# A change to a kernel

A Trainium2 kernel in raw Bass for eight cores. Each change is traced through the code before it is run; then its result is given, and at the end why.

## The inputs

From the reference program:

~~~python
D_MODEL = 1024
BATCH = 8
SEQ = 2048
DEPTH = 1
GRID_W = 64
CTX_LEN = 256
CONV_W = 512
CONV_K = 3
N_HEADS = 8
N_KV_HEADS = 2
HEAD_DIM = 64
ATT_W = N_HEADS * HEAD_DIM
KV_W = N_KV_HEADS * HEAD_DIM
WINDOW = 128
BLOCK = 128
ROPE_BASE = 10000.0
N_GROUPS = 4
EXPERTS_PER_GROUP = 8
N_EXPERTS = N_GROUPS * EXPERTS_PER_GROUP
TOP_K = 2
EXPERT_FF = 256
N_MOD = 6
NORM_EPS = 1e-6
NEG_INF = -1e30
IN_SIZES = (CONV_W, CONV_W, CONV_W, ATT_W, KV_W, KV_W, D_MODEL, D_MODEL)
IN_COLS = sum(IN_SIZES)
KV_OFF = 3 * CONV_W + ATT_W
kernel_name = 'hybrid_shortconv_swa_hmoe_dit_block'
def setup_inputs(seed: int = 0) -> dict:
    key = jax.random.key(seed)
    ks = jax.random.split(key, 24)
    f32 = jnp.float32
    D = D_MODEL
    def nrm(k, shape, scale):
        return jax.random.normal(k, shape, f32) * scale
    return {
        'x': nrm(ks[0], (BATCH, SEQ, D), 1.0),
        'c': nrm(ks[1], (BATCH, D), 1.0),
        'ctx': nrm(ks[2], (BATCH, CTX_LEN, D), 1.0),
        'c_ctx': nrm(ks[3], (D,), 1.0),
        'w_ada': nrm(ks[4], (DEPTH, D, N_MOD * D), 0.5 * D ** -0.5),
        'b_ada': nrm(ks[5], (DEPTH, N_MOD * D), 0.02),
        'norm1_g': 1.0 + nrm(ks[6], (DEPTH, D), 0.01),
        'w_in': nrm(ks[7], (DEPTH, D, IN_COLS), D ** -0.5),
        'w_conv': nrm(ks[8], (DEPTH, CONV_K, CONV_W), CONV_K ** -0.5),
        'b_conv': nrm(ks[9], (DEPTH, CONV_W), 0.02),
        'w_a': nrm(ks[10], (DEPTH, CONV_W, D), CONV_W ** -0.5),
        'w_b': nrm(ks[11], (DEPTH, ATT_W, D), ATT_W ** -0.5),
        'sink': nrm(ks[12], (DEPTH, N_HEADS), 0.5),
        'w_o': nrm(ks[13], (DEPTH, D, D), D ** -0.5),
        'norm2_g': 1.0 + nrm(ks[14], (DEPTH, D), 0.01),
        'w_group': nrm(ks[15], (DEPTH, D, N_GROUPS), D ** -0.5),
        'b_group': nrm(ks[16], (DEPTH, N_GROUPS), 0.01),
        'w_router': nrm(ks[17], (DEPTH, D, N_EXPERTS), D ** -0.5),
        'b_router': nrm(ks[18], (DEPTH, N_EXPERTS), 0.01),
        'w_up': nrm(ks[19], (DEPTH, N_EXPERTS, D, 2 * EXPERT_FF), D ** -0.5),
        'w_down': nrm(ks[20], (DEPTH, N_EXPERTS, EXPERT_FF, D), EXPERT_FF ** -0.5),
        'final_g': 1.0 + nrm(ks[21], (D,), 0.01),
    }
~~~

## The kernel

This version passes the check below. Parts that the changes do not touch are left out, as marked.

~~~python
import heapq
from contextlib import ExitStack
import numpy as np
import concourse.bass as bass
import concourse.bacc as bacc
import concourse.mybir as mybir
from concourse.bass_utils import run_bass_kernel_spmd
F32 = mybir.dt.float32
BF16 = mybir.dt.bfloat16
F16 = mybir.dt.float16
I32 = mybir.dt.int32
ALU = mybir.AluOpType
AF = mybir.ActivationFunctionType
AX = mybir.AxisListType
L = 2048
CTX = 256
D = 1024
NE = 32
BIG = 1.0e30
CAP = 256
# ... lines 21 to 30 stand in the diff
GSC = 2048.0
# ... lines 32 to 37 stand in the diff
        self.nc = nc
        self.stack = stack
# ... lines 40 to 50 stand in the diff
        if key not in self.dsems:
            self.dsems[key] = self.stack.enter_context(self.nc.semaphore("dsem_%d" % len(self.dsems)))
        return self.dsems[key]
# ... lines 54 to 79 left out
        for s_, k_ in [tuple(d) for d in a.ap][1:]:
# ... lines 81 to 88 left out
    def op(self, eng, fn, reads=(), writes=(), dma=None, cost=None, fast=False):
        oid = len(self.ops)
        deps = set()
        rd, wr = [], []
        for a in reads:
            k, c = self._where(a)
            if k is not None and k[0] == "psum":
                wr.append((k, c))
            else:
# ... lines 98 to 142 stand in the diff
        n = len(ops)
        cuts, join = self.region
        lo, hi = cuts[0], cuts[-1]
# ... lines 146 to 150 left out
        st = self._run(list(range(lo)), window, lat, None)
# ... lines 152 to 158 left out
        self.ops = [ops[i] for i in order]
        for o in self.ops:
            o["deps"] = set(pos[d] for d in o["deps"])
# ... lines 162 to 167 stand in the diff
        inside = set(ids)
        for i in ids:
            o = ops[i]
            left[i] = 0
            at[i] = 0.0
            for d in o["deps"]:
                if d in inside:
                    left[i] += 1
                    succ[d].append(i)
                elif st is not None:
                    at[i] = max(at[i], ops[d]["end"] + lat)
# ... lines 179 to 185 stand in the diff
        where = {i: k for k, i in enumerate(ids)}
        done = [False] * n
# ... lines 188 to 194 stand in the diff
                if left[s_] == 0:
                    heapq.heappush(ev, (at[s_], 0, s_))
# ... lines 197 to 201 left out
        def advance(t):
            nonlocal tprev
            while tprev < t - 1e-9:
                rt = rates(tprev)
                nxt = t
                for r in rings:
                    q = rings[r][0]
                    if q and r in rt:
                        nxt = min(nxt, tprev + q[0][1] / rt[r])
                    elif q:
                        nxt = min(nxt, max(q[0][2], tprev + 1e-6))
                dt = nxt - tprev
                tprev = nxt
# ... lines 215 to 220 left out
        def next_dma(t):
            best = None
            rt = rates(t)
            for r in rings:
                q = rings[r][0]
                if q:
                    c = t + q[0][1] / rt[r] if r in rt else q[0][2]
                    best = c if best is None else min(best, c)
            return best
# ... lines 230 to 236 stand in the diff
                t = nd
            t = max(t, tprev)
# ... lines 239 to 243 left out
            for e in self.ENGS:
                if free[e] > t + 1e-9 or not ready[e]:
                    continue
                if where[ready[e][0]] > oldest + window:
                    continue
# ... lines 249 to 256 stand in the diff
                    oldest += 1
                heapq.heappush(ev, (free[e], 1, i))
                if o["dma"] is not None:
                    rings[e][0].append([i, max(cd, 0.02), t + ce + 1.0])
# ... lines 261 to 266 stand in the diff
        ops = self.ops
        for o in ops:
            for d in o["deps"]:
# ... lines 270 to 277 left out
        lo, hi = cuts[0], cuts[-1]
# ... lines 279 to 294 left out
        for i, o in enumerate(ops):
# ... lines 296 to 312 left out
            for k, v in need.items():
# ... lines 314 to 316 left out
                waits.append((k, v))
            prog[e][sum(1 for c in cuts if i >= c)].append((waits, o))
# ... lines 319 to 326 left out
        with nc.Block() as block:
            for e in self.ENGS:
                parts = prog[e]
                fin = final if e == "sp" else []
                def body(eng, parts=parts, fin=fin, e=e):
                    def emit_ops(lst):
                        for waits, o in lst:
                            for k, v in waits:
                                eng.wait_ge(sems[k], v)
# ... lines 336 to 339 left out
                    def emit_region(j):
                        v_ = eng.value_load(self.flags[j], min_val=0, max_val=1)
                        with eng.If(v_ > 0):
                            emit_ops(parts[j + 1])
                            if e == "pool":
                                for k, v in rfinal[j]:
                                    eng.wait_ge(sems[k], v)
# ... lines 347 to 352 left out
                    for k, v in fin:
                        eng.wait_ge(sems[k], v)
# ... lines 355 to 357 left out
    ts = float(sum(c for c, _ in side)) or 1.0
# ... lines 359 to 369 left out
def build_program():
    nc = bacc.Bacc("TRN2", target_bir_lowering=False)
    def DIN(n, s):
        return nc.dram_tensor(n, list(s), F32, kind="ExternalInput").ap()
# ... lines 374 to 376 left out
    wsl_d = DIN("wsl", [8, 128, 4096]); wkv_d = DIN("wkv", [128, 2048])
# ... lines 378 to 384 left out
    wbf_d = nc.dram_tensor("wbf", [NPRE, 128, 6144], BF16).ap()
    hd_d = nc.dram_tensor("hd", [L, D], BF16).ap()
    yd_d = nc.dram_tensor("yd", [2 * L, D], BF16).ap()
    out_d = nc.dram_tensor("out", [L, D], F32, kind="ExternalOutput").ap()
    with ExitStack() as st:
        sb = st.enter_context(nc.sbuf_tensor("sb", [128, SBW], F32))
        ps = [st.enter_context(nc.psum_tensor("ps%d" % i, [128, 512], F32)) for i in range(8)]
        S = Sched(nc, st)
        def view(off, n, dt=F32):
            assert off % 4 == 0
            if dt in (BF16, F16):
                return sb[:, off // 4:(off + 2 * n) // 4].bitcast(dt)
            v = sb[:, off // 4:off // 4 + n]
            return v if dt == F32 else v.bitcast(dt)
# ... lines 399 to 404 left out
        def const(n, dt=F32):
            es = 2 if dt in (BF16, F16) else 4
            return view(alloc(n * es), n, dt)
# ... lines 408 to 410 left out
        wrt = const(288, BF16).rearrange("p (k n) -> p k n", n=36); brtb = const(36)
        ones1 = const(128, BF16); g12 = const(32).rearrange("p (k t) -> p k t", t=16)
        gpa = const(96, F16).rearrange("p (a k t) -> p a k t", k=2, t=16)
# ... lines 414 to 420 stand in the diff
        QO0 = alloc(16384)
        QO = [view(QO0 + c * 4096, 2048, BF16).rearrange("p (j n) -> p j n", n=512) for c in range(4)]
        UC0 = alloc(16400)
        UC = view(UC0, 8200, BF16).rearrange("p (j n) -> p j n", n=2050)
        UCf = view(UC0, 4100).rearrange("p (j n) -> p j n", n=1025)
        Z1 = alloc(4608)
# ... lines 427 to 437 left out
        W1 = alloc(65536)
# ... lines 439 to 442 left out
        xn = [view(T0 + 10240 + i * 2048, 1024, BF16) for i in range(2)]
# ... lines 444 to 455 left out
        def slotf(i):
            return view(wbytes[i], 4096, BF16)
        cxw = [slot(0), slot(1)]
        mod1 = view(wbytes[2], 4096).rearrange("p (a n) -> p a n", n=1024)
# ... lines 460 to 467 left out
        xs = [view(M0 + i * 4096, 1024) for i in range(4)] + [view(P0 + i * 4096, 1024) for i in range(2)]
# ... lines 469 to 471 left out
        HX = HT0 + 32768
# ... lines 473 to 492 left out
        def gdma(out, in_, key, reads=(), also=()):
            S.op("pool", lambda e: e.dma_start(out=out, in_=in_), reads=reads, writes=[out] + list(also), dma=key, cost=nbytes(out) / 340e3)
        def sdma(out, in_, key, reads=(), also=()):
            S.op("sp", lambda e: e.dma_start(out=out, in_=in_), reads=reads, writes=[out] + list(also), dma=key, cost=nbytes(out) / 300e3)
# ... lines 497 to 509 left out
        def act(out, in_, func, scale=1.0, extra=(), accum=None):
            w = [out] + ([accum] if accum is not None else [])
            if accum is None:
                S.op("act", lambda e: e.activation(out=out, in_=in_, func=func, scale=scale), reads=[in_] + list(extra), writes=w)
            else:
                S.op("act", lambda e: e.activation(out=out, in_=in_, func=func, accum_out=accum), reads=[in_], writes=w)
        def tt(out, a, b, op, eng="dve"):
            S.op(eng, lambda e: e.tensor_tensor(out=out, in0=a, in1=b, op=op), reads=[a, b], writes=[out])
        def ttb(out, a, b, op, rd):
            S.op("dve", lambda e: e.tensor_tensor(out=out, in0=a, in1=b, op=op), reads=rd, writes=[out])
        def ts(out, a, s1, s2, o0, o1=None, rd=(), eng="dve"):
            if o1 is None:
                S.op(eng, lambda e: e.tensor_scalar(out=out, in0=a, scalar1=s1, scalar2=None, op0=o0), reads=[a] + list(rd), writes=[out])
            else:
                S.op(eng, lambda e: e.tensor_scalar(out=out, in0=a, scalar1=s1, scalar2=s2, op0=o0, op1=o1), reads=[a] + list(rd), writes=[out])
        def stt(out, a, s, b, o0, o1, rd=(), eng="dve"):
            S.op(eng, lambda e: e.scalar_tensor_tensor(out=out, in0=a, scalar=s, in1=b, op0=o0, op1=o1), reads=[a, b] + list(rd), writes=[out])
        def cpy(out, a, eng="dve"):
            S.op(eng, lambda e: e.tensor_copy(out=out, in_=a), reads=[a], writes=[out], fast=a.dtype == BF16)
# ... lines 529 to 539 left out
        sdma(ccs, cc_d, "c_cc")
        sdma(esb, sink_d.partition_broadcast(128), "c_sink")
        sdma(badab, bada1_d, "c_bada")
# ... lines 543 to 556 stand in the diff
        def pre_step():
            h = _ph[0]
            if h >= 4 * NPRE:
                return
# ... lines 561 to 567 stand in the diff
                out.append(s_)
                for _ in range((i + 1) * k // len(lst) - i * k // len(lst)):
                    out.append((0.0, pre_step))
# ... lines 571 to 576 left out
        gdma(kvw.rearrange("p k n -> p (k n)"), wkv_d, "c_kv")
        gdma(slotf(1), wsl_d[1], ("w", 1))
        gdma(pmb, pm_d, "c_pm")
# ... lines 580 to 586 stand in the diff
            gdma(wrt.rearrange("p k n -> p (k n)"), wrt_d, "c_wrt", [("xl", 17)])
            gdma(rb, rb_d, "c_rb", [("xl", 17)])
# ... lines 589 to 593 left out
        for o in (64, 129):
            v_ = Vx[:, :, o:o + 1]
# ... lines 596 to 615 left out
        def rs_a(rs, s_):
            ts(rs, s_, 1.0 / D, 1e-6, ALU.mult, ALU.add)
            act(rs, rs, AF.Sqrt)
        def n1_apply(t):
# ... lines 620 to 626 stand in the diff
            psb = b_[:, :].bitcast(BF16)
            x2 = xn[t % 2]
            def fn(e):
# ... lines 630 to 633 left out
            S.op("pe", fn, reads=[x2, identb], writes=[b_[:]], cost=0.8)
            return b_
        def n1_copy(t, b_):
# ... lines 637 to 643 stand in the diff
        def n1_step(t):
            def f():
                n1_sq(t)
                rs_a(rstd[:, t:t + 1], ss[:, t:t + 1])
                recip(rstd[:, t:t + 1], rstd[:, t:t + 1])
                n1_copy(t, n1_apply(t))
            return f
        def cx_step(c, j):
            def f():
                w_ = cxw[j // 2]; jj = j % 2
                bA = bank("main"); bB = bank("main")
                mm(bA[:], [(bA[:], w_[:, k, 2 * jj * 128:(2 * jj + 1) * 128], HT[c][:, k, :], k == 0, k == 7) for k in range(8)],
                   [w_[:, :, 2 * jj * 128:(2 * jj + 1) * 128], HT[c]])
                mm(bB[:], [(bB[:], w_[:, k, (2 * jj + 1) * 128:(2 * jj + 2) * 128], HT[c][:, k, :], k == 0, k == 7) for k in range(8)],
                   [w_[:, :, (2 * jj + 1) * 128:(2 * jj + 2) * 128], HT[c]])
                act(tmpA[j % 2], bA[:], AF.Copy)
                tt(UC[:, j, 1 + c * 512:1 + (c + 1) * 512], bB[:], tmpA[j % 2], ALU.mult)
# ... lines 661 to 676 left out
        def v_step(tiles):
            def f():
# ... lines 679 to 686 left out
                src = bV[:, 0:n * 128].rearrange("p (t v d) -> p t v d", v=2, d=64)
# ... lines 688 to 693 left out
        for pc in (0, 2049):
            v_ = UC[:, :, pc:pc + 1]
            S.op("dve", lambda e, v_=v_: e.memset(v_, 0.0), writes=[v_])
        for c in range(4):
# ... lines 698 to 704 stand in the diff
                late_loads3()
        bK = bank("main")
        mm(bK[:], [(bK[:, 0:256], kvw[:, k, 0:128], HT[4][:, k, :], k == 0, k == 7) for k in range(8)], [kvw[:, :, 0:128], HT[4]])
# ... lines 708 to 718 left out
            def f():
                mod2_load(n)
                w2 = wsb[n % 2 if n < 6 else 2]
                w_ = w2.rearrange("p (k n) -> p k n", n=512)
                b_ = bank("misc")
                lst = []
                for j in range(4):
                    for k in range(8):
                        lst.append((b_[:, j:j + 1], w_[:, k, j * 128:(j + 1) * 128], scb1[:, k:k + 1], k == 0, k == 7))
                mm(b_[:], lst, [w2, scb1])
                tt(mod2T[:, n * 4:(n + 1) * 4], b_[:, 0:4], b2T[:, n * 4:(n + 1) * 4], ALU.add)
            return f
        def expand(vecT, dst, scale=1.0):
# ... lines 732 to 748 left out
        def b_step(c, j):
            def f():
                i = _cv[0] % 2
# ... lines 752 to 758 stand in the diff
                mm(b_[:], [(b_[:], bw[:, k, j * 128:(j + 1) * 128], HT[c][:, k, :], k == 0, k == 7) for k in range(8)],
                   [bw[:, :, j * 128:(j + 1) * 128], HT[c]])
                tt(UC[:, j, o0:o0 + 512], b_[:], t_, ALU.mult)
# ... lines 762 to 775 left out
        def sc_step(pair, i):
            def f():
                bs_, lst, rd = [], [], []
# ... lines 779 to 822 left out
            def f():
                ot = otm[n % 2]
                b_ = bank("misc")
                psb = b_[:, :].bitcast(BF16)
                S.op("pe", lambda e: [e.transpose(psb[:, j * 128:(j + 1) * 128], ot[:, j * 128:(j + 1) * 128], identb) for j in range(4)][-1],
                     reads=[ot, identb], writes=[b_[:]], cost=0.4)
                act(QO[n // 4][:, :, (n % 4) * 128:(n % 4 + 1) * 128], psb[:, 0:512].rearrange("p (j n) -> p j n", n=128), AF.Copy)
# ... lines 830 to 839 left out
        main = []
        for i, s_ in enumerate(qs + bs):
# ... lines 842 to 847 left out
            def f():
                h, k2 = divmod(q, 4)
                s_ = wst[q % 2]
                gdma(s_, wo_d[h, :, k2 * 1024:(k2 + 1) * 1024], ("wst", q % 2))
                g_ = G1[:, h * 512:(h + 1) * 512]
                ttb(wov[h][:, 2 * k2:2 * k2 + 2, :], s_.rearrange("p (k n) -> p k n", n=512), g_.unsqueeze(1).to_broadcast([128, 2, 512]), ALU.mult, [s_, g_])
# ... lines 854 to 876 left out
            def f():
                c, i = divmod(t, 4)
                for h in range(2):
                    b_ = bank("main")
                    m_ = mT[c % 2][:, :, i * 128:(i + 1) * 128]
                    mm(b_[:], [(b_[:], m_[:, k, :], wov[h][:, k, :], k == 0, k == 7) for k in range(8)], [m_, wov[h]])
                    xv = x1t(t)[:, 2 * h:2 * h + 2, :]
                    tt(xv, xv, q4(b_[:]), ALU.add)
                act(q4(junkw), x1t(t), AF.Square, accum=ss2[:, t:t + 1])
            return f
        def rstd2_step(t0, n):
            def f():
                r_ = rstd2[:, t0:t0 + n]
                rs_a(r_, ss2[:, t0:t0 + n])
                recip(r_, r_)
# ... lines 892 to 894 left out
        def n2_apply(t):
            def f():
# ... lines 897 to 903 stand in the diff
                b_ = bank("misc")
                psb = b_[:, :].bitcast(BF16)
                x2 = xhb(t)
                def fn(e):
                    ins = None
                    for k in range(8):
                        ins = e.transpose(psb[:, k * 128:(k + 1) * 128], x2[:, k * 128:(k + 1) * 128], identb)
                    return ins
                S.op("pe", fn, reads=[x2, identb], writes=[b_[:]], cost=0.8)
                act(hTt[t % 2], psb.rearrange("p (k n) -> p k n", n=128), AF.Copy)
            return f
        def n2_route(t):
            def f():
                b_ = bank("misc")
                mm(b_[:], [(b_[:, 0:36], hTt[t % 2][:, k, :], wrt[:, k, :], k == 0, k == 7) for k in range(8)], [hTt[t % 2], wrt])
                tt(lg[:, t, :], b_[:, 0:36], brtb, ALU.add)
            return f
        def n2_steps(c):
            ts_ = list(range(4 * c, 4 * c + 4))
            out = [(0.5, rstd2_step(4 * c, 4))]
            for i in range(6):
                if i < 4:
                    out.append((2.0, n2_apply(ts_[i])))
                if 1 <= i <= 4:
                    out.append((1.0, n2_tr(ts_[i - 1])))
# ... lines 929 to 937 stand in the diff
        assert NI == NBLK
        blk_of = [n if k == "s" else NE + n for k, n in items]
        ring = [view(W1 + i * 12288, 6144, BF16) for i in range(NRING)]
        wuv = [r[:, 0:4096].rearrange("p (k n) -> p k n", n=512) for r in ring]
        wdv = [r[:, 4096:6144].rearrange("p (f n) -> p f n", n=1024) for r in ring]
        def W(i, after=(), part=None):
            kind, n = items[i]
            r_ = ring[i % NRING]
            if kind == "s":
                if n in pre:
                    if part == 1:
                        return
                    S.op("pool", lambda e: e.dma_start(out=r_, in_=wbf_d[pre[n]]), reads=[("wbf", 4 * pre[n] + p) for p in range(4)] + list(after), writes=[r_],
                         dma=("wr", i % NRING), cost=4.8)
# ... lines 952 to 956 left out
            else:
                def fn(e):
# ... lines 959 to 962 left out
        i32r = rc[:, 0:32]; thr7 = rc[:, 32:39]; tokc = rc[:, 57:89].rearrange("p (k t) -> p k t", t=16)
# ... lines 964 to 966 left out
        Kh = [view(R0 + k * 1024, 512, BF16).rearrange("p (t n) -> p t n", n=32) for k in range(2)]
# ... lines 968 to 973 left out
        OB = view(R0 + 5760, 1024, F16).rearrange("p (t k n) -> p t k n", k=2, n=128)
# ... lines 975 to 978 left out
        def red(out, a, op, cost=0.6):
            S.op("dve", lambda e: e.tensor_reduce(out=out, in_=a, axis=AX.X, op=op), reads=[a], writes=[out], cost=cost)
        def argmax_onehot(src, tmp, oh_, m_, x_, nt, ncol):
            bc = lambda a: a.unsqueeze(2).to_broadcast([128, nt, ncol])
            io = i32r[:, 0:ncol].unsqueeze(1).to_broadcast([128, nt, ncol])
# ... lines 984 to 988 left out
        def route_steps(c):
            tl = slice(4 * c, 4 * c + 4)
            smc = lambda a: sm[:, a, tl]
            def pick():
# ... lines 993 to 995 left out
                ttb(gsh[:, tl, :], lgg, smc(0).unsqueeze(2).to_broadcast([128, 4, 4]), ALU.subtract, [lgg, smc(0)])
                ts(gtm[:, 1], gtm[:, 1], BIG, -BIG, ALU.mult, ALU.add)
                ttb(ml.rearrange("p t (g n) -> p t g n", n=8), lge.rearrange("p t (g n) -> p t g n", n=8),
# ... lines 999 to 1004 stand in the diff
                bR = bank("main")
                o4 = bR[:, 0:128].rearrange("p (t n) -> p t n", n=32)
# ... lines 1007 to 1011 left out
                mm(bR[:], lst, [rb, ones1, r_M[:, 0:4 * c + 4, :]])
                for k in range(2):
# ... lines 1014 to 1020 stand in the diff
                    ttb(OB[:, :, k, 32:128].rearrange("p t (a n) -> p t a n", n=32), Kh[k][:, tl, :].unsqueeze(2).to_broadcast([128, 4, 3, 32]),
                        g_.unsqueeze(3).to_broadcast([128, 4, 3, 32]), ALU.mult, [Kh[k][:, tl, :], g_])
            def table(cols, start, stop, bk=None):
                def f():
                    tb_ = bk or tbank
                    for t in range(4):
                        for k in range(2):
                            ring_ = ohA if c < 3 else ohB
                            o_ = ring_[_oh[0] % len(ring_)]
# ... lines 1030 to 1092 left out
        OV0 = OB0 + 8192
        YL0 = M0 + 8192
        H30 = HT0 + 24576
        Q30 = QO0 + 12288
        def transposed(tbk, m, o, b_, more=None):
# ... lines 1098 to 1103 left out
            return b_[:, 0:256].rearrange("p (s n) -> p s n", n=128)
        def slot_rows(ab, n, ro, to, o):
            v_ = view(o, 2 * n).rearrange("p (s n) -> p s n", n=n)
# ... lines 1107 to 1118 stand in the diff
            stt(m_, m_, 1.0 / GSC, ab[:, :, 2 * n:3 * n], ALU.mult, ALU.add)
            stt(go, m_, 1.0 / GSC, ab[:, :, n:2 * n], ALU.mult, ALU.add)
        slot_rows(transposed(tbank, NE, H30, bank("misc")), NE, rowi[0], toki[0], H30 + 1024)
# ... lines 1122 to 1139 left out
        OB15 = view(Z1 + 4224, 480, BF16).rearrange("p (i n) -> p i n", n=NDYN)
        OBV15 = view(Z1 + 5184, 1920, F16).rearrange("p (i n) -> p i n", n=4 * NDYN)
# ... lines 1142 to 1153 left out
        def over_b():
# ... lines 1155 to 1163 left out
            stt(blk, rkf[:, 0, :], 0.5, blk, ALU.is_gt, ALU.mult)
            ts(blk, blk, -1.0, None, ALU.add)
# ... lines 1166 to 1172 stand in the diff
                    in1=g_.unsqueeze(3).to_broadcast([128, 16, 3, NDYN]), op=ALU.mult), reads=[OB15[:, ks, :], g_], writes=[OBV15[:, ks, NDYN:4 * NDYN]], cost=0.9)
        def over_c(q):
            def f():
                for i in range(8 * q, 8 * q + 8):
                    o_ = ohC[_oh[0] % 4]
                    _oh[0] += 1
                    r_ = rkf[:, 1, i:i + 1]
                    S.op("dve", lambda e, o_=o_, r_=r_: e.tensor_scalar(out=o_, in0=i256, scalar1=r_, scalar2=None, op0=ALU.is_equal),
                         reads=[rb, r_], writes=[o_], cost=0.22)
                    mm(bO[:], [(bO[0:4 * NDYN, 0:256], OBV15[:, i, :], o_, i == 0, i == 31)], [o_, OBV15[:, i, :]])
            return f
        over_at = {0: [over_a], 1: [over_b]}
        for q in range(4):
            over_at[2 + q // 2] = over_at.get(2 + q // 2, []) + [over_c(q)]
        def over_d():
            ab = transposed(bO, 4 * NDYN, OV0 + 1280, bO)
            slot_rows(ab, NDYN, rowi[1], toki[1], OV0 + 2304)
            slot_gates(ab, NDYN, gslot[1], OV0 + 2304)
        over_at[3].append(over_d)
# ... lines 1192 to 1203 stand in the diff
                x_ = XG[(i % 4) * 2 + s]
                kd, n = items[i]
                ix = toki[0 if kd == "s" else 1][:, s, n:n + 1]
# ... lines 1207 to 1209 left out
        def T(i):
            for s in range(2):
                x_ = XG[(i % 4) * 2 + s]
                psb = ps[s][:, :].bitcast(BF16)
                def fn(e, x_=x_, psb=psb):
# ... lines 1215 to 1231 left out
        def F(i):
            r = i % NRING
            S.op("dve", lambda e: e.tensor_tensor(out=wdv[r], in0=wdv[r], in1=G2b.unsqueeze(1).to_broadcast([128, 2, 1024]), op=ALU.mult),
                 reads=[wdv[r], G2b, toki[0]], writes=[wdv[r]], cost=1.2)
# ... lines 1236 to 1242 stand in the diff
                    w_ = wdv[r][:, :, h * 512:(h + 1) * 512]
# ... lines 1244 to 1249 stand in the diff
                kd, n = items[i]
                ix = rowi[0 if kd == "s" else 1][:, s, n:n + 1]
                S.op("pool", lambda e, q=q, ix=ix: e.indirect_dma_start(
                    out=yd_d, out_offset=bass.IndirectOffsetOnAxis(ap=ix, axis=0),
                    in_=YB[q], in_offset=None, bounds_check=2 * L - 1, oob_is_err=False),
                    reads=[YB[q], ix], writes=[("yd", i, s)], dma=("YB", q), cost=0.8 if items[i][0] == "s" else 0.05)
        G(0)
        G(1)
        W(4, [toki[0]])
        G(2)
# ... lines 1260 to 1267 stand in the diff
                    T(i + 1)
                if i < hi:
# ... lines 1270 to 1278 stand in the diff
                    sdma(FGt, fg_d.partition_broadcast(128), 'c_fg')
                if i + 5 < hi:
# ... lines 1281 to 1290 stand in the diff
            for i in range(i0, min(i0 + NRING, i1)):
                W(i)
                if i < i0 + 4:
# ... lines 1294 to 1323 stand in the diff
            rs_a(r_, ss3[:, t0:t1])
            recip(r_, r_)
# ... lines 1326 to 1379 left out
    return np.ascontiguousarray(np.concatenate([a, b], axis=2))
def _route_consts():
    rc = np.zeros((128, NRC), dtype=np.float32)
# ... lines 1383 to 1389 stand in the diff
    rc[:, 121:136] = np.arange(NDYN)
    rc[:, 136:183] = np.arange(NBLK)
    rb = np.zeros((128, 432), dtype=np.float32)
# ... lines 1393 to 1411 left out
    rc, rb = _route_consts()
# ... lines 1413 to 1436 left out
    res = run_bass_kernel_spmd(nc, in_maps, core_ids=list(range(8)))
    return np.stack([np.asarray(res.results[b]["out"], dtype=np.float32) for b in range(8)], axis=0)
~~~

## The check

Each version is built for the chip and then run in the instruction-level simulator with its race detector on. The run must end, and the outputs must be finite and agree with the reference within bounds. A version can fail by a data race, a semaphore race, a deadlock, NaN or inf, wrong values, a read of memory that it has not written, or a refusal by the build. The simulator fills memory that was never written with NaN and refuses most reads of bytes that still belong to an earlier tile.

## Change 1, to the kernel above

~~~diff
--- before.py
+++ after.py
@@ -21,10 +21,12 @@
 NDYN = 15
 KDYN = 2
 KREG = (2, 5, NDYN)
-NPRE = 18
+NPRE = 21
+XC = 8
+PX = [18, 20]
 PRED = 3
-PREC = 4.1
-PREK = (14, 16, 16, 16, 10)
+PREC = 3.3
+PREK = (14, 16, 16, 16, 12)
 NBLK = NE + NDYN
 NRING = 6
 OOBV = 1 << 20
@@ -32,6 +34,59 @@
 NRC = 352
 SBW = 53200
 WINDOW = 300
+class Track:
+    def __init__(self):
+        self.lw = np.full(SBW, -1, dtype=np.int64)
+        self.rids, self.rcells = [], []
+        self.rlo = np.zeros(1 << 15, dtype=np.int64)
+        self.rhi = np.full(1 << 15, -1, dtype=np.int64)
+        self.res = {}
+    def copy(self):
+        t = Track()
+        t.lw = self.lw.copy()
+        t.rids, t.rcells = list(self.rids), list(self.rcells)
+        t.rlo, t.rhi = self.rlo.copy(), self.rhi.copy()
+        t.res = {k: [v[0], list(v[1])] for k, v in self.res.items()}
+        return t
+    def deps(self, deps, rd, wr):
+        for k, c in rd:
+            if k is None:
+                deps.update(np.unique(self.lw[c]).tolist())
+            else:
+                st = self.res.get(k)
+                if st is not None and st[0] is not None:
+                    deps.add(st[0])
+        for k, c in wr:
+            if k is None:
+                deps.update(np.unique(self.lw[c]).tolist())
+                m = len(self.rids)
+                for j in np.nonzero((self.rlo[:m] <= c[-1]) & (self.rhi[:m] >= c[0]))[0]:
+                    hit = np.isin(self.rcells[j], c, assume_unique=True)
+                    if hit.any():
+                        deps.add(self.rids[j])
+                        left = self.rcells[j][~hit]
+                        self.rcells[j] = left
+                        self.rlo[j], self.rhi[j] = (left[0], left[-1]) if len(left) else (0, -1)
+            else:
+                st = self.res.get(k)
+                if st is not None:
+                    if st[0] is not None:
+                        deps.add(st[0])
+                    deps.update(st[1])
+    def note(self, oid, rd, wr):
+        for k, c in rd:
+            if k is None:
+                j = len(self.rids)
+                self.rids.append(oid)
+                self.rcells.append(c)
+                self.rlo[j], self.rhi[j] = c[0], c[-1]
+            else:
+                self.res.setdefault(k, [None, []])[1].append(oid)
+        for k, c in wr:
+            if k is None:
+                self.lw[c] = oid
+            else:
+                self.res[k] = [oid, []]
 class Sched:
     ENGS = ("pe", "act", "dve", "pool", "sp")
     def __init__(self, nc, stack):
@@ -40,11 +95,7 @@
         self.ops = []
         self.esem = {e: stack.enter_context(nc.semaphore("sem_" + e)) for e in self.ENGS}
         self.dsems = {}
-        self.lw = np.full(SBW, -1, dtype=np.int64)
-        self.rids, self.rcells = [], []
-        self.rlo = np.zeros(1 << 15, dtype=np.int64)
-        self.rhi = np.full(1 << 15, -1, dtype=np.int64)
-        self.res = {}
+        self.trackers = [Track()]
         self.cache = {}
         self.region = None
     def _dsem(self, key):
@@ -98,45 +149,13 @@
                 rd.append((k, c))
         for a in writes:
             wr.append(self._where(a))
-        for k, c in rd:
-            if k is None:
-                deps.update(np.unique(self.lw[c]).tolist())
-            else:
-                st = self.res.get(k)
-                if st is not None and st[0] is not None:
-                    deps.add(st[0])
-        for k, c in wr:
-            if k is None:
-                deps.update(np.unique(self.lw[c]).tolist())
-                m = len(self.rids)
-                for j in np.nonzero((self.rlo[:m] <= c[-1]) & (self.rhi[:m] >= c[0]))[0]:
-                    hit = np.isin(self.rcells[j], c, assume_unique=True)
-                    if hit.any():
-                        deps.add(self.rids[j])
-                        left = self.rcells[j][~hit]
-                        self.rcells[j] = left
-                        self.rlo[j], self.rhi[j] = (left[0], left[-1]) if len(left) else (0, -1)
-            else:
-                st = self.res.get(k)
-                if st is not None:
-                    if st[0] is not None:
-                        deps.add(st[0])
-                    deps.update(st[1])
+        for tr in self.trackers:
+            tr.deps(deps, rd, wr)
         deps.discard(-1)
-        self.ops.append(dict(eng=eng, fn=fn, deps=deps, dma=dma, sig=False, cost=self._cost(eng, writes, dma, cost, fast)))
-        for k, c in rd:
-            if k is None:
-                j = len(self.rids)
-                self.rids.append(oid)
-                self.rcells.append(c)
-                self.rlo[j], self.rhi[j] = c[0], c[-1]
-            else:
-                self.res.setdefault(k, [None, []])[1].append(oid)
-        for k, c in wr:
-            if k is None:
-                self.lw[c] = oid
-            else:
-                self.res[k] = [oid, []]
+        two = eng == "dve" and sum(1 for k, c in rd if k is None and len(c) >= 64) >= 2
+        self.ops.append(dict(two=two, eng=eng, fn=fn, deps=deps, dma=dma, sig=False, cost=self._cost(eng, writes, dma, cost, fast)))
+        for tr in self.trackers:
+            tr.note(oid, rd, wr)
         return oid
     def order(self, window, lat=0.15):
         ops = self.ops
@@ -162,6 +181,8 @@
     def _run(self, ids, window, lat, st):
         ops = self.ops
         n = len(ids)
+        if st is not None:
+            st["out"] = []
         succ = {i: [] for i in ids}
         left = {}
         at = {}
@@ -179,7 +200,7 @@
         ready = {e: [] for e in self.ENGS}
         ev = []
         if st is None:
-            st = dict(free={e: 0.0 for e in self.ENGS}, rings={"pool": [[], 0.8], "sp": [[], 0.2]}, t=0.0, out=[])
+            st = dict(free={e: 0.0 for e in self.ENGS}, rings={"pool": [[], 0.8], "sp": [[], 0.2]}, t=0.0, out=[], pb=0.0)
         free, rings, out = st["free"], st["rings"], st["out"]
         tprev = st["t"]
         oldest = 0
@@ -188,7 +209,7 @@
         def finish(i, end):
             o = ops[i]
             o["end"] = end
-            for s_ in succ[i]:
+            for s_ in succ.get(i, ()):
                 same = ops[s_]["eng"] == o["eng"] and o["dma"] is None
                 at[s_] = max(at[s_], end + (0.02 if same else lat))
                 left[s_] -= 1
@@ -230,7 +251,10 @@
         for i in ids:
             if left[i] == 0:
                 heapq.heappush(ev, (at[i], 0, i))
+        keep = None
         while len(out) < n or any(rings[r][0] for r in rings):
+            if len(out) == n and keep is None:
+                keep = (tprev, {r: [list(q) for q in rings[r][0]] for r in rings})
             nd = next_dma(tprev)
             t = ev[0][0] if ev else nd
             if nd is not None and nd < t:
@@ -249,8 +273,12 @@
                 i = heapq.heappop(ready[e])
                 o = ops[i]
                 ce, cd = o["cost"]
+                if o["two"]:
+                    ce += max(0.0, st["pb"] - t)
                 o["t"] = t
                 free[e] = t + ce
+                if e == "pool" and o["dma"] is None:
+                    st["pb"] = t + ce
                 out.append(i)
                 done[where[i]] = True
                 while oldest < n and done[oldest]:
@@ -261,6 +289,10 @@
                 else:
                     finish(i, t + ce)
         assert len(out) == n
+        if keep is not None:
+            tprev = keep[0]
+            for r in rings:
+                rings[r][0] = keep[1][r]
         st["t"] = tprev
         return st
     def emit(self):
@@ -414,7 +446,7 @@
         gslot = [const(2 * n_).rearrange("p (s n) -> p s n", n=n_) for n_ in (NE, NDYN)]
         rowi = [const(2 * n_, I32).rearrange("p (s n) -> p s n", n=n_) for n_ in (NE, NDYN)]
         toki = [const(2 * n_, I32).rearrange("p (s n) -> p s n", n=n_) for n_ in (NE, NDYN)]
-        eidi = const(2 * NDYN, I32); dsm = const(16); rb = const(432, BF16)
+        eidi = const(2 * NDYN, I32); dsm = const(16); tks = const(32).rearrange("p (k t) -> p k t", t=16); rb = const(432, BF16)
         HT0 = alloc(36864)
         HT = [view(HT0 + c * 8192, 4096, BF16).rearrange("p (k n) -> p k n", n=512) for c in range(4)]
         HT.append(view(HT0 + 32768, 2048, BF16).rearrange("p (k n) -> p k n", n=256))
@@ -543,14 +575,17 @@
         sdma(ngt, ng1_d, "c_ng1")
         def x_load(t):
             src = x_d[t * 128:(t + 1) * 128, :] if t < 16 else ctx_d[(t - 16) * 128:(t - 15) * 128, :]
-            sdma(xs[t % 6], src, ("xs", t % 6), also=[("xl", t)])
+            if t < 6:
+                sdma(xs[t % 6], src, ("xs", t % 6), also=[("xl", t)])
+            else:
+                gdma(xs[t % 6], src, ("xsg", t % 6), also=[("xl", t)])
         for t in range(6):
             x_load(t)
         sdma(identf, id_d, "c_idf")
         sdma(wcs, wc_d, "c_wc"); sdma(bcs, bc_d, "c_bc")
         sdma(b2T, bada2_d, "c_b2"); sdma(ng2T, ng2_d, "c_ng2")
         sdma(brtb, brt_d.partition_broadcast(128), "c_brt")
-        pre = {e_: i_ for i_, e_ in enumerate(list(range(6, 16)) + list(range(17, 32, 2)))}
+        pre = {e_: i_ for i_, e_ in enumerate(list(range(6, 18)) + list(range(19, 32, 2))+PX)}
         assert len(pre) == NPRE
         _ph = [0]
         prel = sorted(pre)
@@ -561,7 +596,7 @@
             _ph[0] += 1
             q, p = divmod(h, 4)
             o_ = wbf_d[q, p * 32:(p + 1) * 32, :]; i_ = wex_d[prel[q], p * 32:(p + 1) * 32, :]
-            S.op("pool", lambda e: e.dma_start(out=o_, in_=i_), reads=[("wbf", h - PRED)] if h >= PRED else [("xl", 17)], writes=[("wbf", h)], dma=("wbf", h % PRED), cost=PREC)
+            S.op("pool", lambda e: e.dma_start(out=o_, in_=i_), reads=[("wbf", h - PRED)] if h >= PRED else [("xl", XC)], writes=[("wbf", h)], dma=("wbf", h % PRED), cost=PREC)
         def mix(lst, k):
             out = []
             for i, s_ in enumerate(lst):
@@ -580,7 +615,7 @@
         def late_loads():
             gdma(C2, c2_d, "c_c2", [("xl", 5)]); gdma(S2, s2_d, "c_s2", [("xl", 5)])
         def late_loads2():
-            gdma(slotf(6), wsl_d[2], ("w", 6), [("xl", 13)])
+            gdma(slotf(6), wsl_d[2], ("w", 6), [("xl", 11)])
         def late_loads3():
             gdma(slotf(7), wsl_d[3], ("w", 7), [("xl", 17)])
             gdma(m01, m01_d, "c_m01", [("xl", 17)])
@@ -620,7 +655,7 @@
             c = 0 if t < 16 else 1
             x_ = xs[t % 6]
             stt(x_, x_, rstd[:, t:t + 1], mod1[:, 2 * c + 1, :], ALU.mult, ALU.mult, rd=[rstd[:, t:t + 1]])
-            tt(xn[t % 2], x_, mod1[:, 2 * c, :], ALU.add, eng="pool" if t % 3 == 2 else "dve")
+            tt(xn[t % 2], x_, mod1[:, 2 * c, :], ALU.add)
             if t + 6 < 18:
                 x_load(t + 6)
             b_ = bank("misc")
@@ -637,7 +672,7 @@
             src = b_[:, :].bitcast(BF16).rearrange("p (k n) -> p k n", n=128)
             cc_, tc = (t // 4, t % 4) if t < 16 else (4, t - 16)
             dst = HT[cc_][:, :, tc * 128:(tc + 1) * 128]
-            if t % 2 == 0:
+            if t % 4 != 3:
                 act(dst, src, AF.Copy)
             else:
                 cpy(dst, src)
@@ -698,7 +733,12 @@
             main = [(3.4, cx_step(c, j)) for j in range(4)]
             main += [(1.9, proj_step(kvw[:, :, 0:128], c, kT[:, c * 512:(c + 1) * 512])), (1.7, v_step(range(4 * c, 4 * c + 4)))]
             nxt = range(4 * c + 4, 4 * c + 8) if c < 3 else range(16, 18)
-            weave(main, [(1.0, n1_step(t)) for t in nxt])
+            n1s = []
+            for t in nxt:
+                n1s.append((1.0, n1_step(t)))
+                if t >= XC:
+                    n1s.append((0.0, pre_step))
+            weave(main, n1s)
             if c == 1:
                 late_loads2()
             if c == 2:
@@ -752,7 +792,9 @@
                 _cv[0] += 1
                 t_ = cvt[i]
                 o0 = c * 512
-                ts(t_, UC[:, j, o0:o0 + 512], wcs[:, j * 3:j * 3 + 1], bcs[:, j:j + 1], ALU.mult, ALU.add, rd=[wcs, bcs])
+                u_ = UC[:, j, o0:o0 + 512]
+                S.op("act", lambda e: e.activation(out=t_, in_=u_, func=AF.Identity, bias=bcs[:, j:j + 1], scale=wcs[:, j * 3:j * 3 + 1]),
+                     reads=[u_, wcs, bcs], writes=[t_])
                 stt(t_, UC[:, j, o0 + 1:o0 + 513], wcs[:, j * 3 + 1:j * 3 + 2], t_, ALU.mult, ALU.add, rd=[wcs])
                 stt(t_, UC[:, j, o0 + 2:o0 + 514], wcs[:, j * 3 + 2:j * 3 + 3], t_, ALU.mult, ALU.add, rd=[wcs])
                 b_ = bank("main")
@@ -897,7 +939,8 @@
                 xb = xhb(t)
                 stt(q4(t1f), x1t(t), rstd2[:, t:t + 1], q4(A2b), ALU.mult, ALU.mult, rd=[rstd2[:, t:t + 1]])
                 tt(xb, t1f, B2b, ALU.add)
-                S.op("pool", lambda e: e.dma_start(out=hd_d[t * 128:(t + 1) * 128, :], in_=xb), reads=[xb], writes=[("hd", t)], dma=("hd", t % 4), cost=0.9)
+                hd_ = hd_d[(t // 2) * 256:(t // 2 + 1) * 256, :].rearrange("(p k) n -> p k n", k=2)[:, t % 2, :]
+                S.op("pool", lambda e: e.dma_start(out=hd_, in_=xb), reads=[xb], writes=[("hd", t)], dma=("hd", t % 4), cost=0.9)
             return f
         def n2_tr(t):
             def f():
@@ -929,9 +972,10 @@
                 if i >= 2:
                     out.append((0.5, n2_route(ts_[i - 2])))
             return out
-        items = [("s", e_) for e_ in range(NE)]
+        items = [("s", e_) for e_ in range(NE) if e_ % 8 != 7]
         for k_ in range(KDYN):
             items.insert(12 + k_ * 20 // KDYN, ("d", k_))
+        items += [("s", e_) for e_ in (7, 15, 23, 31)]
         NA = len(items)
         items += [("d", k) for k in range(KDYN, NDYN)]
         NI = len(items)
@@ -999,6 +1043,11 @@
                     gtm[:, 1].unsqueeze(3).to_broadcast([128, 4, 4, 8]), ALU.add, [lge, gtm[:, 1]])
                 argmax_onehot(ml, tmp, Kh[0][:, tl, :], smc(2), smc(3), 4, 32)
                 stt(ml, Kh[0][:, tl, :], -BIG, ml, ALU.mult, ALU.add)
+                k8 = Kh[0][:, tl, :].rearrange("p t (g n) -> p t g n", n=8)[:, :, :, 7]
+                sg = smc(9)
+                S.op("dve", lambda e: e.tensor_reduce(out=sg, in_=k8, axis=AX.X, op=ALU.add), reads=[k8], writes=[sg], cost=0.2)
+                ts(sg, sg, -2.0, 1.0, ALU.mult, ALU.add)
+                ttb(tks[:, :, tl], tokc[:, :, tl], sg.unsqueeze(1).to_broadcast([128, 2, 4]), ALU.mult, [tokc[:, :, tl], sg])
                 argmax_onehot(ml, tmp, Kh[1][:, tl, :], smc(4), smc(5), 4, 32)
                 tt(r_M[:, tl, :], Kh[0][:, tl, :], Kh[1][:, tl, :], ALU.add)
             def rank():
@@ -1014,7 +1063,7 @@
                     tmp = tm32[1 + k]
                     ttb(tmp, o4, Kh[k][:, tl, :], ALU.mult, [bR[:], Kh[k][:, tl, :]])
                     red(rk[:, k, tl], tmp, ALU.add, 0.25)
-                    ttb(OB[:, :, k, 0:32], Kh[k][:, tl, :], tokc[:, k, tl].unsqueeze(2).to_broadcast([128, 4, 32]), ALU.mult, [Kh[k][:, tl, :], tokc])
+                    ttb(OB[:, :, k, 0:32], Kh[k][:, tl, :], tks[:, k, tl].unsqueeze(2).to_broadcast([128, 4, 32]), ALU.mult, [Kh[k][:, tl, :], tks[:, k, tl]])
             def gate_cols():
                 for k in range(2):
                     g_ = gpa[:, :, k, tl].rearrange("p a t -> p t a")
@@ -1107,12 +1156,12 @@
             e0 = view(o + 512, 2 * n).rearrange("p (s n) -> p s n", n=n)
             k_ = view(o + 1024, 2 * n).rearrange("p (s n) -> p s n", n=n)
             a_ = ab[:, :, 0:n]
-            ts(k_, a_, 0.0, -4.0, ALU.is_lt, ALU.mult)
-            stt(v_, k_, 2.0, a_, ALU.add, ALU.mult)
-            stt(v_, k_, -0.25, v_, ALU.mult, ALU.add)
+            ts(k_, a_, 0.0, -2.0, ALU.is_lt, ALU.mult)
+            stt(v_, k_, 1.0, a_, ALU.add, ALU.mult)
             ts(e0, a_, 0.0, float(OOBV), ALU.is_equal, ALU.mult)
-            stt(ro, v_, -2.0, e0, ALU.add, ALU.add)
-            ts(to, ro, 1, None, ALU.logical_shift_right)
+            stt(to, v_, -1.0, e0, ALU.add, ALU.add)
+            stt(v_, v_, -1.0, e0, ALU.add, ALU.add)
+            stt(ro, k_, -0.5 * L, v_, ALU.mult, ALU.add)
         def slot_gates(ab, n, go, o):
             m_ = view(o, 2 * n).rearrange("p (s n) -> p s n", n=n)
             cpy(m_, ab[:, :, 3 * n:4 * n])
@@ -1166,7 +1215,7 @@
             ttb(OB15, i15.unsqueeze(1).to_broadcast([128, 32, NDYN]), blk.unsqueeze(2).to_broadcast([128, 32, NDYN]), ALU.is_equal, [i15, blk])
             for k in range(2):
                 ks = slice(k * 16, (k + 1) * 16)
-                ttb(OBV15[:, ks, 0:NDYN], OB15[:, ks, :], tokc[:, k, :].unsqueeze(2).to_broadcast([128, 16, NDYN]), ALU.mult, [OB15[:, ks, :], tokc])
+                ttb(OBV15[:, ks, 0:NDYN], OB15[:, ks, :], tks[:, k, :].unsqueeze(2).to_broadcast([128, 16, NDYN]), ALU.mult, [OB15[:, ks, :], tks])
                 g_ = gpa[:, :, k, :].rearrange("p a t -> p t a")
                 S.op("dve", lambda e, ks=ks, g_=g_: e.tensor_tensor(
                     out=OBV15[:, ks, NDYN:4 * NDYN].rearrange("p t (a n) -> p t a n", n=NDYN), in0=OB15[:, ks, :].unsqueeze(2).to_broadcast([128, 16, 3, NDYN]),
@@ -1192,12 +1241,17 @@
         XG = [view(XG0 + i * 2048, D, BF16) for i in range(8)]
         for i in range(8):
             act(view(XG0 + i * 2048, 512), view(HT0, 512), AF.Copy, scale=0.0)
+        act(view(YL0 + 6144, 512), view(HT0, 512), AF.Copy, scale=0.0)
         YB = [view(OB0 + i * 2048, 1024, BF16) for i in range(4)] + [view(YL0 + i * 2048, 1024, BF16) for i in range(4)]
         FGt = view(Z1 + 4096, 1024)
         XT = [view(H30 + i * 4096, 2048, BF16).rearrange("p (k n) -> p k n", n=256) for i in range(2)]
         acT = [view(Q30 + i * 1024, 512, BF16).rearrange("p (f n) -> p f n", n=256) for i in range(2)]
         sab = [view(UC0 + i * 4100 + 3072, 256, BF16) for i in range(2)]
-        junk2 = [view(Z1 + i * 2048, 1024, BF16) for i in range(2)]
+        YLt = [view(Z1 + i * 2048, 1024, BF16) for i in range(2)]
+        junk2 = [XG[0], XG[1]]
+        PL = [view(o, 2048, BF16).rearrange("p (q k n) -> p q k n", k=2, n=128) for o in (HX, OV0)]
+        tkf = stat[:, 100:116].rearrange("p (s n) -> p s n", n=8); tki = stat[:, 116:118]
+        LE = items[NA - 1][1]
         hdk = [("hd", t) for t in range(16)]
         def G(i):
             for s in range(2):
@@ -1236,7 +1290,7 @@
         def Dn(i):
             r = i % NRING
             for s in range(2):
-                yb = YB[(i % 4) * 2 + s]
+                yb = YLt[s] if i == NA - 1 else YB[(i % 4) * 2 + s]
                 for h in range(2):
                     b = ps[4 + (i * 4 + s * 2 + h) % 3]
                     a_ = acT[i % 2][:, :, s * 128:(s + 1) * 128]
@@ -1244,6 +1298,27 @@
                     mm(b[:], [(b[:], a_[:, f, :], w_[:, f, :], f == 0, f == 1) for f in range(2)], [a_, w_])
                     g_ = gslot[0 if items[i][0] == "s" else 1][:, s, items[i][1]:items[i][1] + 1]
                     act(yb[:, h * 512:(h + 1) * 512], b[:], AF.Copy, scale=g_, extra=[g_])
+        def Z():
+            for s in range(2):
+                ix = rowi[0][:, s, LE:LE + 1]
+                S.op("pool", lambda e, ix=ix: e.indirect_dma_start(
+                    out=yd_d, out_offset=bass.IndirectOffsetOnAxis(ap=ix, axis=0),
+                    in_=YB[7], in_offset=None, bounds_check=2 * L - 1, oob_is_err=False),
+                    reads=[YB[7], ix], writes=[("yz", s)], dma=("yz", s), cost=0.8)
+        def last_tok():
+            tl_ = toki[0][:, :, LE]
+            cpy(tki, tl_)
+            for s in range(2):
+                ts(tkf[:, s, :], i32r[:, 0:8], -256.0, tki[:, s:s + 1], ALU.mult, ALU.add, rd=[tki])
+        def last_place(s):
+            def f():
+                io = i256.rearrange("p (n k) -> p k n", k=2).unsqueeze(1).to_broadcast([128, 8, 2, 128])
+                tk = tkf[:, s, :].unsqueeze(2).unsqueeze(3).to_broadcast([128, 8, 2, 128])
+                S.op("dve", lambda e: e.tensor_tensor(out=PL[s], in0=io, in1=tk, op=ALU.is_equal), reads=[rb, tkf[:, s, :]], writes=[PL[s]], cost=2.3)
+            return f
+        over_at[3].append(last_tok)
+        over_at[6] = [last_place(0)]
+        over_at[7] = [last_place(1)]
         def O(i):
             for s in range(2):
                 q = (i % 4) * 2 + s
@@ -1260,8 +1335,12 @@
         W(5, [toki[0]])
         G(3)
         T(0)
+        Z()
         def run_items(lo, hi):
             for i in range(lo, hi + 1):
+                if i == NA - 1:
+                    Dn(i - 1)
+                    O(i - 1)
                 if i < hi:
                     U(i)
                 if i + 1 < hi:
@@ -1270,9 +1349,10 @@
                     F(i)
                 for f_ in over_at.get(i, []):
                     f_()
-                if i > lo:
+                if i > lo and i != NA - 1:
                     Dn(i - 1)
-                    O(i - 1)
+                    if i != NA:
+                        O(i - 1)
                 if i == lo:
                     G(lo + 4)
                 if i == 12:
@@ -1281,10 +1361,20 @@
                     G(i + 5)
                 if i > lo and i - 1 + NRING < hi:
                     W(i - 1 + NRING)
+        yord = [(0, 0), (1, 0), (2, 0), (0, 1), (1, 1), (2, 1)] + [(q, b) for q in range(3, 8) for b in range(2)]
+        yq = {qb: view(W1 + ((12 + j) % 18) * 4096, 2048, BF16).rearrange("p (k n) -> p k n", n=1024) for j, qb in enumerate(yord)}
+        def yload(q, b, eng, ydk):
+            y_ = yq[q, b]
+            src = yd_d[b * L + q * 256:b * L + (q + 1) * 256, :].rearrange("(p k) n -> p k n", k=2)
+            S.op(eng, lambda e: e.dma_start(out=y_, in_=src), reads=ydk, writes=[y_], dma=("YT", b, q % 4), cost=1.7)
         run_items(0, NA)
+        ydk = [("yd", i, s) for i in range(NA - 1) for s in range(2)] + [("yz", s) for s in range(2)]
+        for q, b in yord:
+            yload(q, b, "sp", ydk if b or q > 2 else [("yd", i, s) for i in range(NA - 4) for s in range(2)])
         for e_ in ("pe", "act", "dve", "pool"):
             S.op(e_, lambda e: e.nop(), reads=[eidi], writes=[("br", e_)], cost=0.05)
         cuts = [len(S.ops)]
+        alt = S.trackers[0].copy()
         i0 = NA
         for k0, k1 in zip(KREG, KREG[1:]):
             i1 = i0 + k1 - k0
@@ -1294,30 +1384,27 @@
                     G(i)
             T(i0)
             run_items(i0, i1)
+            ydk = ydk + [("yd", i, s) for i in range(i0, i1) for s in range(2)]
+            for q, b in yord:
+                yload(q, b, "pool", ydk)
             cuts.append(len(S.ops))
             i0 = i1
         join = S.op("pool", lambda e: e.nop(), writes=[("join", 0)], cost=0.05)
         S.region = (cuts, join)
         S.flags = [eidi[0:1, NDYN + k0:NDYN + k0 + 1] for k0 in KREG[:-1]]
-        NYT = 8
-        YT = [view(W1 + i * 4096, 2048, BF16).rearrange("p (k n) -> p k n", n=1024) for i in range(NYT)]
-        ydk = [("yd", i, s) for i in range(NI) for s in range(2)]
-        def yload(t):
-            y_ = YT[t % NYT]
-            S.op("sp", lambda e: e.dma_start(out=y_, in_=yd_d[t * 256:(t + 1) * 256, :].rearrange("(p k) n -> p k n", k=2)),
-                 reads=ydk, writes=[y_], dma=("YT", t % NYT), cost=1.7)
-        for t in range(NYT):
-            yload(t)
+        S.trackers.append(alt)
         setpool("main", range(8))
         def sum_step(t):
-            y_ = YT[t % NYT]
+            q, k_ = divmod(t, 2)
             for h in range(2):
                 b_ = bank("main")
-                mm(b_[:], [(b_[:], identb, y_[:, k_, h * 512:(h + 1) * 512], k_ == 0, k_ == 1) for k_ in range(2)], [identb, y_])
+                hs = slice(h * 512, (h + 1) * 512)
+                ya = yq[q, 0][:, k_, hs]; yb = yq[q, 1][:, k_, hs]
+                mm(b_[:], [(b_[:], identb, ya, True, False), (b_[:], identb, yb, False, False)]
+                   + [(b_[:], PL[s][:, q, k_, :], YLt[s][:, hs], False, s == 1) for s in range(2)],
+                   [identb, ya, yb] + [PL[s][:, q, k_, :] for s in range(2)] + [YLt[s][:, hs] for s in range(2)])
                 xv = x1t(t)[:, 2 * h:2 * h + 2, :]
                 tt(xv, xv, q4(b_[:]), ALU.add)
-            if t + NYT < 16:
-                yload(t + NYT)
             act(q4(junk2[t % 2]), x1t(t), AF.Square, accum=ss3[:, t:t + 1])
         def out_step(t0, t1):
             r_ = rstd3[:, t0:t1]
@@ -1383,7 +1470,8 @@
     p = np.arange(128)
     rc[:, 0:32] = np.arange(32)
     rc[:, 32:39] = CAP * np.arange(1, 8)
-    tok1 = np.arange(16)[None, :] * 128 + p[:, None] + 1
+    t = np.arange(16)[None, :]
+    tok1 = (t // 2) * 256 + 2 * p[:, None] + t % 2 + 1
     rc[:, 57:73] = tok1
     rc[:, 73:89] = -tok1
     rc[:, 89:121] = 1.0
~~~

### Trace

1. Hunks in order.
- Constants: `NPRE` 18 to 21, `PX = [18, 20]`, `XC`, `PREC`, `PREK`.
- `Track` takes over the dependency maps; `Sched` holds a list of trackers.
- `_run`: a cost term for two-input DVE ops, and ring state kept across runs.
- New const `tks`.
- `x_load`: t >= 6 moves to the Pool queue with key `xsg`.
- `pre`: new expert list; `pre_step` is gated on `("xl", XC)` and woven into the norm steps.
- `n1_apply` and `n1_copy` change engines; the first conv tap moves to ACT.
- `hd_d` rows are permuted.
- `items`: experts 7, 15, 23, 31 go last.
- `tks` gets its sign from `k8`; `slot_rows` uses new arithmetic; `tok1` is permuted.
- `YLt`, `PL`, `Z`, `last_tok`, `last_place`: the last expert is added by PE instead of being scattered.
- `yq`/`yload` run before the cut and inside the regions; `sum_step` uses four matmuls per bank.

2. Tracker. `deps` and `note` hold the old bodies. `alt` is copied at `cuts[0]` and appended after the regions, so a later read of `yq` depends on both the SP load before the cut and the Pool reload inside a region. That covers both branch outcomes. Does anything lose a dependency? Ops between the copy and the append are noted only in the main tracker, which is still consulted. Closed.

3. `_run`. `keep` restores pending ring entries, and `finish` uses `succ.get(i, ())`. Could an entry replayed in a later run decrement `left` twice? `succ` is built only from that run's ids, so an outside id yields an empty tuple. This affects estimated order only. Closed.

4. Token ids. Tile t, partition p gets id (t//2)*256 + 2p + t%2. For t=0, p=5 that is 10; for t=15, p=127 it is 1792+254+1 = 2047. `hd_` takes group t//2, row 2p + t%2: the same id. `yload` reads row q*256 + 2p + k, and `sum_step` uses `divmod(t, 2)`: the same again. Closed.

5. `slot_rows`. For a = +11: k=0, v=11, to=10, ro=10. For a = -11: k=-2, v=(-1)(-11)=11, to=10, ro=2048+10=2058. Empty slot, a=0: to = -1+1048576 = 1048575, above every token or row limit. The old `v_` read survives because `v_` is updated after `to`. Closed.

6. Signs. A first choice with e%8==7 gives `sg` = 1*-2+1 = -1, so that row moves to half b=1 and the second choice to b=0. A second choice with e%8==7 keeps -tok and stays in b=1. Both choices lie in one group, so they cannot both be such an expert. The four late experts therefore write only b=1. With 28 + 2 + 4 items, NA=34, and items 30..33 are the late ones, so the first three b=0 loads waiting on `range(NA - 4)` = 0..29 read no row that is still to be written. The width of `sm`, for `smc(9)`, is in a part left out.

7. Last expert. LE=31. Item 33 writes `YLt`, and its rows of `yd` receive zeros from `Z`, whose source `YB[7]` at YL0+6144 is zeroed by ACT first. Item 3 overwrites `YB[7]`, and the tracker orders that after the reads in `Z`. At i=33 `Dn(32)` and `O(32)` run early; at i=34 `Dn(33)` runs without `O`. `PL[s]` compares 2n+k (0..255, exact in bf16) with id-256q. An empty slot gives at least 1046783, so no match. In `sum_step` the first matmul of each bank clears the bits and the other three add, as the Trainium skill's PSUM page requires. Closed.

8. `yq` space. Index (12+j)%18 for j=0..15: j=0..2 lie in ring slot 4 (last item 28), j=3..5 in slot 5 (item 29), and j=15 has index 9, in slot 3 (item 33). 18*4096 = 73728 = 6*12288, the ring's own size. The tracker orders each load after the last reader. Closed.

9. Semaphores of `yload`: key `("YT", b, q % 4)`. Loads (0,1) and (4,1) share a key, fill different buffers, and neither waits for the other. `op` adds no dependency by key. `sum_step(0)` waits on the first while the second may be in flight. The Trainium skill's DMA page says two DMAs in flight on one semaphore let a wait pass early. The lines of `emit` that form the wait values, and any wait it adds for a shared key, are left out. A semaphore race is possible but not settled.

10. Region scatters against the SP loads. `O(34)` writes `("yd", 34, s)`, which no earlier load names, so nothing printed orders a region scatter after late SP reads of `yd_d`. It matters only if a flag is set, meaning more than two overflow blocks. With 4096 assignments over 32 experts (mean 128) and CAP=256, that is unlikely.

11. Conv tap on ACT. `activation` with [P,1] bias and scale computes scale*in+bias, as before. Its reads list `u_`, `wcs` and `bcs`. Closed.

12. Pre-converted weights. The list is 6..17 (12 experts), then 19, 21, ..., 31 (7), then 18, 20: 21 in all, so the assert holds. By position, pre[17]=11, pre[19]=12, pre[21]=13, pre[31]=18, pre[18]=19, pre[20]=20. The writer uses `prel = sorted(pre)`, the keys in numeric order: 6..17, 18, 19, 20, 21, 23, 25, 27, 29, 31. Do the two orders agree? `pre_step` fills `wbf_d[q, ...]` from `wex_d[prel[q], ...]`. First trip q=0: expert 6, and pre[6]=0, agreed. Middle trip q=12: expert 18 is written, but `W` reads `wbf_d[pre[n]]`, and pre[19]=12, so expert 19 receives expert 18's weights. q=13: expert 19's weights go to expert 21. Last trip q=20: expert 31's weights go to expert 20. Expert 18 reads index 19, which holds 29.

13. Does any line reconcile them? The old list was ascending, so position equalled sorted rank; appending `PX` breaks that. The hunk ends at `prel = sorted(pre)` with `def pre_step` directly after, so no line reorders. All four parts of every index are still written, and the reads list `("wbf", 4 * pre[n] + p)`, so there is neither a race nor an unwritten read. The values are finite but belong to other experts, for 18, 19, 20, 21, 23, 25, 27, 29 and 31: nine of the 32 experts. Roughly a quarter of the routed contributions are unrelated vectors of ordinary size.

14. Weighing. Step 12 is certain on every schedule and is large. Step 9 could be reported earlier, during the run, but rests on emission lines left out; step 10 needs a branch that is unlikely to be taken. The forecast is a run that ends with finite outputs that disagree with the reference, because `pre` and `sorted(pre)` index `wbf_d` differently.

Verdict before the run: it gives wrong values (chance of passing: 3 in 100).

### Result

The version failed with a semaphore race.

~~~text
SemaphoreRace: PE (I-7085) waits for semaphore $201 dsem_96 >= 16, which can be met by SP (I-13845) (incremented it to 16) and also by SP (I-13869) (incremented it to 32): on hardware the wait may pass after either.
~~~

## Trying a fix

Step 9 found this: `("YT", b, q % 4)` gives loads q and q+4 one semaphore, so PE's wait for 16 on dsem_96 can follow SP's I-13845 or I-13869. Load q+4 must wait for load q, as `wbf` already does by `PRED`. Step 12's index mismatch is mended too.

~~~diff
--- before.py
+++ after.py
@@ -589,5 +589,5 @@
         assert len(pre) == NPRE
         _ph = [0]
-        prel = sorted(pre)
+        prel = list(pre)
         def pre_step():
             h = _ph[0]
@@ -1367,5 +1367,6 @@
             y_ = yq[q, b]
             src = yd_d[b * L + q * 256:b * L + (q + 1) * 256, :].rearrange("(p k) n -> p k n", k=2)
-            S.op(eng, lambda e: e.dma_start(out=y_, in_=src), reads=ydk, writes=[y_], dma=("YT", b, q % 4), cost=1.7)
+            S.op(eng, lambda e: e.dma_start(out=y_, in_=src), reads=ydk + ([("yl", b, q - 4)] if q > 3 else []), writes=[y_, ("yl", b, q)],
+                 dma=("YT", b, q % 4), cost=1.7)
         run_items(0, NA)
         ydk = [("yd", i, s) for i in range(NA - 1) for s in range(2)] + [("yz", s) for s in range(2)]
~~~

The read of `("yl", b, q - 4)` makes the increment to 32 follow the 16 that PE counts, so PE's wait is sound, and no semaphore is added. `yord` issues q before q+4, so no cycle arises. `list(pre)` makes the writer follow the index that `W` reads, closing wrong values the race hid. The left-out lines of `emit` and the width of `sm` remain as risks. Chance of passing: 88 in 100.

The patched version passed the check.

The run confirms that the race is gone and that outputs agree; the patched version was not run on a chip. The patch cures the fault, giving up the overlap of loads q and q+4 in each pair. The try's "Load q+4 must wait for load q" is too strong: a separate semaphore would also do. `list(pre)` was not tested alone. Step 10's unordered region scatter is left as it was; a region that runs reloads every `yq` buffer after its own scatters, so bytes that an SP load read too early are replaced.

## Why change 1 failed

For a wait for at least a count, an uncounted increment is safe when it is ordered after the wait or after the increments that the wait counted. Here it was ordered after neither. The Trainium skill's DMA page supports this: with two DMAs in flight on one semaphore, the later one's engine completions can fill the count early. A chip can read stale `yq` bytes.

Before the change, `YT[t % NYT]` tied key to buffer, so the load of t+8 waited for the PE reads in `sum_step(t)`.

The trace in hindsight. Step 9 cited the right rule but ended "possible but not settled", in case an unseen line added a wait for a shared key. The printed code was enough to rank it first: `for q, b in yord:` issues both SP loads of every pair before any `sum_step`. The buffer of (4,1) is j=9, index 21 % 18 = 3, which `sum_step(0)` does not read. A race reported during the run precedes any comparison of outputs, so step 14's forecast of a run that ends with finite, wrong outputs was false.

Steps 12 and 13 hold on a recount, with nine experts affected, but the race stopped the version before that showed. The patched version mends it with `list(pre)`. Step 10's unordered scatter is unchanged there and is not shown to have been reached.

To carry over. When a change issues more loads up front, list for each completion key all DMAs that use it and, where a wait counts only some of them, check that each later one waits for the earlier DMA or for its consumer; a separate buffer per load removes the dependency that a reused buffer had supplied.
